# A change to a kernel

A Trainium2 kernel in raw Bass. Each change is traced through the code before it is run; then its result is given, and at the end why.

## The inputs

From the reference program:

~~~python
D_MODEL = 1024
BATCH = 1
SEQ = 256
DEPTH = 2
N_A_LAYERS = DEPTH // 2
N_B_LAYERS = DEPTH - N_A_LAYERS
DN_ALPHA = (2.0 * DEPTH) ** 0.25
DN_BETA = (8.0 * DEPTH) ** -0.25
LN_EPS = 1e-5
HEAD_NORM_EPS = 1e-6
MIX_WIDTH = D_MODEL
MEM_LEN = 256
MEM_HEADS = 4
MEM_HEAD_DIM = D_MODEL // 16
MEM_WIDTH = MEM_HEADS * MEM_HEAD_DIM
GLA_HEADS = 4
GLA_DV = (MIX_WIDTH - MEM_WIDTH) // GLA_HEADS
GLA_DK = GLA_DV // 2
GLA_GATE_RANK = 16
GLA_TAU = 16.0
GLA_CHUNK = 64
GLA_QK_WIDTH = GLA_HEADS * GLA_DK
GLA_V_WIDTH = GLA_HEADS * GLA_DV
DIL_PAIRS = ((128, 1), (512, 4), (2048, 16))
DIL_GROUPS = len(DIL_PAIRS)
DIL_SLOTS = 6
DIL_HEAD_DIM = (MIX_WIDTH - MEM_WIDTH) // DIL_SLOTS
DIL_BLOCK = 128
DIL_Q_WIDTH = DIL_GROUPS * DIL_SLOTS * DIL_HEAD_DIM
DIL_KV_WIDTH = DIL_SLOTS * DIL_HEAD_DIM
PEER_N_KEYS = 128
PEER_EXPERTS = PEER_N_KEYS * PEER_N_KEYS
PEER_HEADS = 8
PEER_TOPK = 16
PEER_QDIM = 256
PEER_HALF = PEER_QDIM // 2
PEER_TOKEN_BLOCK = 128
A_IN_WIDTH = A_M1
def setup_inputs(seed=0):
    out = dict(first_inputs(seed))
    for name, value in second_inputs(seed + 1).items():
        if name != "x":
            out[name + "_2"] = value
    return out
def setup_inputs(seed=0):
    import zlib
    import numpy as np
    out = dict(_drawn_inputs(seed))
    spreads = {}
    factors = {'a_b_gate': 6.52,
     'a_norm_g': 4.709,
     'nsa_cmp_pos_k_2': 24.504,
     'nsa_cmp_pos_v_2': 24.417,
     'nsa_cmp_w1_k_2': 3.265,
     'nsa_cmp_w2_k_2': 3.28,
     'moe_b_grp_2': 25.906,
     'moe_b_rt_2': 20.159}
    for name, (base, spread) in spreads.items():
        noise = np.random.default_rng([zlib.crc32(name.encode()), seed]).standard_normal(out[name].shape)
        drawn = base * np.exp(spread * noise) if base else spread * noise
        out[name] = jnp.asarray(drawn.astype(out[name].dtype))
    for name, factor in factors.items():
        out[name] = (out[name] * factor).astype(out[name].dtype)
    return out
~~~

## The kernel

This version passes the check below. Parts that the changes do not touch are left out, as marked.

~~~python
from contextlib import ExitStack
import numpy as np
import concourse.bass as bass
from concourse import mybir
F32 = mybir.dt.float32
F32R = mybir.dt.float32r
F16 = mybir.dt.float16
I32 = mybir.dt.int32
U32 = mybir.dt.uint32
ALU = mybir.AluOpType
ACT = mybir.ActivationFunctionType
AX_X = mybir.AxisListType.X
T = 256
D = 1024
NEG = -1.0e30
ALPHA = float(np.float32((2.0 * 2) ** 0.25))
# ... lines 17 to 19 left out
TWO_PI_2 = float(np.float32(2 * np.pi - 6.28125))
TWO_PI_3 = float(2 * np.pi - 6.28125 - float(np.float32(2 * np.pi - 6.28125)))
MAGIC = 12582912.0
LATE = ("dil0", "dil1", "causal1", "sbadd", "scan", "glamask", "slots")
def constant_columns():
    p = np.arange(128)[:, None]
    c = np.arange(128)[None, :]
    cols = {}
    cols["ident"] = (p == c)
    cols["iota"] = np.broadcast_to(c, (128, 128))
    cols["causal"] = np.where(p >= c, 0.0, NEG)
    i0 = p
    i1 = p + 128
    j = np.arange(256)[None, :]
    def dil(i, jj):
        near = (i - jj >= 0) & (i - jj <= 128)
        by4 = (i - jj >= 0) & ((i - jj) % 4 == 0)
        by16 = (i - jj >= 0) & ((i - jj) % 16 == 0)
        return np.where(np.concatenate([near, by4, by16], axis=1), 0.0, NEG)
    cols["dil0"] = dil(i0, c)
    cols["dil1"] = dil(i1, j)
    cols["causal1"] = np.where(i1 >= j, 0.0, NEG)
    cols["tri"] = (p >= c)
    cols["ones"] = np.ones((128, 128))
    sb = np.concatenate([p < j, p < c], axis=1)
    cols["sbadd"] = np.where(sb, 0.0, NEG)
    cols["glamask"] = (p // 64 == c // 64) & (p <= c)
# ... lines 47 to 52 stand in the diff
    cols["cmp"] = np.concatenate([np.where(end <= i0, 0.0, NEG), np.where(end <= i1, 0.0, NEG)], axis=1)
    cols["cmpok"] = np.concatenate([i0 >= 31, i1 >= 31], axis=1)
    begin = np.concatenate([[0], np.cumsum(16 // np.arange(1, 16))])
    cols["rows"] = np.broadcast_to(np.concatenate([begin, np.diff(begin, prepend=0), np.arange(16)])[None, :], (128, 48))
    half = 32
    inv = np.float32(10000.0) ** (-np.arange(half, dtype=np.float32) / np.float32(half))
    cols["inv"] = np.broadcast_to(inv.astype(np.float32)[None, :], (128, 32))
    where, parts = {}, ([], [])
    at = [0, 0]
    for k, v in cols.items():
        v = np.ascontiguousarray(v, dtype=np.float32)
        a = int(k in LATE)
        where[k] = (at[a], v.shape[1])
        at[a] += v.shape[1]
        parts[a].append(v)
    return [np.concatenate(x, axis=1) for x in parts], where
class Signal:
    def __init__(self, sem):
        self.sem, self.n, self.value = sem, 0, {}
    def next(self, *names):
        self.n += 1
        for k in names:
            self.value[k] = self.n
        return self.sem, 1
    def at(self, name):
        return self.sem, self.value.get(name, 1) if COUNTING[0] else self.value[name]
    def now(self):
        return self.sem, self.n
# ... lines 81 to 83 left out
class Nothing:
# ... lines 85 to 87 left out
    scalar_tensor_tensor = tensor_reduce = reciprocal = tensor_tensor_reduce = tensor_tensor_scan = op
    bn_stats = bn_aggr = max = max_index = match_replace = copy_predicated = memset = op
    dma_start = preload_act_table_set = then_inc = wait_ge = op
class Engine:
    def __init__(self, e, name):
        self.e, self.name, self.seen, self.held = e, name, {}, {}
    def wait_ge(self, sem, value):
        if value > self.seen.get(id(sem), 0):
            self.seen[id(sem)] = value
            self.e.wait_ge(sem, value)
    def matmul(self, o, l, r, start, stop):
        return self.e.matmul(o, l, r, start=start, stop=stop)
    def transpose(self, o, i, ident):
        return self.e.transpose(o, i, ident)
    def activation(self, o, i, f, **k):
        return self.e.activation(o, i, f, **k)
# ... lines 104 to 109 left out
    def tensor_copy(self, o, i):
        return self.e.tensor_copy(o, i)
    def tensor_tensor(self, o, a, b, op):
        return self.e.tensor_tensor(o, a, b, op)
    def tensor_scalar(self, o, a, s1, s2, op0, op1=None):
        if op1 is None:
            return self.e.tensor_scalar(o, a, s1, None, op0)
        return self.e.tensor_scalar(o, a, s1, s2, op0, op1)
    def stt(self, o, a, s, b, op0, op1):
        return self.e.scalar_tensor_tensor(out=o, in0=a, scalar=s, in1=b, op0=op0, op1=op1)
    def reduce(self, o, i, op):
        return self.e.tensor_reduce(o, i, AX_X, op)
    def reciprocal(self, o, i):
        return self.e.reciprocal(o, i)
# ... lines 124 to 140 left out
    def memset(self, o, x):
        return self.e.memset(o, x)
    def dma_start(self, o, i, **k):
        return self.e.dma_start(o, i, **k)
def build(nc, io, out, consts, where):
    ctx = ExitStack()
    with ctx:
# ... lines 148 to 161 left out
        mix = big[:, 12288:14336].rearrange("p (t d) -> p t d", t=2)
# ... lines 163 to 165 left out
        scr = big[:, 16384:32768]
# ... lines 167 to 184 left out
        cw2 = sb("cw2", [128, 2, 64])
# ... lines 186 to 189 left out
        ps = ctx.enter_context(nc.psum_tensor("ps", [128, 8, 512], F32))
        psf = ps[:, :, :].rearrange("p a b -> p (a b)")
        def C(name, rows=128, a=0, b=None):
            at, w = where[name]
            return cst[0:rows, at + a:at + (w if b is None else b)]
        ident = C("ident")
        psum = Signal(sem("psum_complete"))
# ... lines 197 to 199 left out
        acted = Signal(sem("scalar_result"))
        vec = Signal(sem("vector_result"))
        gps = Signal(sem("pool_result"))
# ... lines 203 to 237 left out
        def round_half(act, name, h):
# ... lines 239 to 248 left out
            act.activation(h_, i_, ACT.Copy).then_inc(*hi.next((name, h)))
# ... lines 250 to 255 left out
        def rest_half(e, name, h):
            h_, l_, i_ = parts(name, h)
            e.wait_ge(*hi.at((name, h)))
            e.tensor_tensor(l_, i_, h_.bitcast(F32), ALU.subtract).then_inc(*lo.next((name, h)))
# ... lines 260 to 267 left out
        def bank(b, n=1):
            return psf[:, b * 512:(b + n) * 512]
        def take(pe, b, n=1):
            for i in range(b, b + n):
                for sig, key in pe.held.get(i, ()):
                    pe.wait_ge(*sig.at(key))
        def give(pe, b, *by):
            pe.held[b] = by
# ... lines 276 to 282 left out
        def busy(pe, n):
            take(pe, 7)
            pe.wait_ge(*gps.at("busy"))
            for _ in range(n):
                pe.matmul(bank(7), gk[:, 0, 0:128], gk[:, :, :].rearrange("p a t -> p (a t)"), True, True)
        def tp(pe, o, i):
            k = i.shape[0]
            return pe.transpose(o, i, C("ident", k, 0, k))
        def step(e, ins):
            sig = vec if e.name == "V" else acted if e.name == "A" else gps
            ins.then_inc(*sig.next())
            e.wait_ge(*sig.now())
# ... lines 295 to 312 left out
        def turn_act(act, key, q, b):
            hi_, _, pc = turned(q, b)
            act.wait_ge(*psum.at((key, q)))
            act.activation(hi_, pc, ACT.Copy).then_inc(*acted.next((key, q)))
        def turn_dve(dve, key, q, b):
            hi_, lo_, pc = turned(q, b)
            dve.wait_ge(*acted.at((key, q)))
            dve.tensor_tensor(lo_, pc, hi_.bitcast(F32), ALU.subtract).then_inc(*vec.next((key, q)))
        ROWS = [(h, t) for h in range(2) for t in range(2)]
        def Tcols(off, width, dst, rows=None):
            return dict(kind="T", off=off, width=width, t=None, dst=dst,
                        src=lambda pv: pv[0:rows or width, 0:T])
        def Nrows(off, width, dst, perm=False):
# ... lines 326 to 341 left out
        def project_pe(pe, p, pr, g, xk, beside):
            w = halves((pr["name"], g))
            outs = list(enumerate(pr["outs"]))
            def column(n, o, i):
                c = 4 * g + i
                pv = bank(out_bank(p, pr, n))
# ... lines 348 to 376 left out
        def project_out(e, p, pr):
            for n, o in enumerate(pr["outs"]):
# ... lines 379 to 381 left out
                if e.name == "V":
                    e.tensor_copy(o["dst"], o["src"](bank(out_bank(p, pr, n)))).then_inc(*vec.next((pr["name"], n)))
                else:
                    e.activation(o["dst"], o["src"](bank(out_bank(p, pr, n))), ACT.Copy).then_inc(*acted.next((pr["name"], n)))
# ... lines 386 to 443 left out
        def heads_step_pe(pe, name, jobs, plan, PT, Pm, s):
# ... lines 445 to 455 left out
            if 0 <= s - 3 < len(jobs):
# ... lines 457 to 460 left out
                if j.get("sum"):
                    pe.wait_ge(*gps.at((name, "sum", i)))
# ... lines 463 to 485 left out
        def heads_step_dve(dve, name, jobs, plan, PT, Pm, Sm, stat, s):
            if 0 <= s - 6 < len(jobs):
# ... lines 488 to 491 left out
                jobs[i]["store"](dve, bank(plan["out", i])[:, 0:E], stat(i)[:, 3:4]).then_inc(*vec.next((name, "stored", i)))
            if 0 <= s - 4 < len(jobs) and (s - 4) % 2 == 0:
# ... lines 494 to 497 left out
                dve.tensor_copy(PT(i)[0:n, 0:nk * 128], bank(plan["turn", i])[0:n, 0:nk * 128]).then_inc(
                    *vec.next((name, "copied", i)))
            if 0 <= s - 3 < len(jobs):
# ... lines 501 to 503 left out
                dve.reciprocal(s4[:, 3:4], s4[:, 2:3]).then_inc(*vec.next((name, "rs", i)))
                for f in jobs[i].get("factors", ()):
                    dve.wait_ge(*vec.now())
                    dve.tensor_tensor(s4[:, 3:4], s4[:, 3:4], f, ALU.mult).then_inc(*vec.next((name, "rs", i)))
            if 0 <= s - 1 < len(jobs):
                i = s - 1
                j, s4, tot = jobs[i], stat(i), total(jobs[i])
                pv = bank(plan["scores", i], (tot + 511) // 512)
# ... lines 512 to 514 left out
                if j["mask"] is not None:
                    dve.add_max(Sm(i)[:, 0:tot], pv[:, 0:tot], j["mask"], j["scale"], s4[:, 0:1]).then_inc(
                        *vec.next((name, "max", i)))
                else:
                    dve.reduce(s4[:, 0:1], pv[:, 0:tot], ALU.max).then_inc(*vec.next((name, "max", i)))
                dve.wait_ge(*vec.now())
                dve.tensor_scalar(s4[:, 1:2], s4[:, 0:1], -1.0 if j["mask"] is not None else -j["scale"], None,
                                  ALU.mult).then_inc(*vec.next((name, "neg", i)))
# ... lines 523 to 525 left out
        def heads_step_act(act, name, jobs, plan, PT, Pm, Sm, stat, s):
            if 0 <= s - 4 < len(jobs) and (s - 4) % 2 == 1:
# ... lines 528 to 533 left out
                act.activation(PT(i)[0:n, 0:nk * 128], bank(plan["turn", i])[0:n, 0:nk * 128], ACT.Copy).then_inc(
                    *acted.next((name, "copied", i)))
            if 0 <= s - 2 < len(jobs):
# ... lines 537 to 542 left out
                act.activation(Pm(i)[:, 0:tot], src[:, 0:tot], ACT.Exp, bias=s4[:, 1:2],
                               scale=1.0 if j["mask"] is not None else j["scale"], accum_out=s4[:, 2:3]).then_inc(
                                   *acted.next((name, "exp", i)))
        def heads_pool(pool, name, jobs, Pm):
            for i, j in enumerate(jobs):
# ... lines 548 to 551 left out
                for g in range(1, j["sum"]):
                    pool.wait_ge(*gps.now())
# ... lines 554 to 565 left out
        def rsqrt(dve, o, v, w, meanwhile=None):
# ... lines 567 to 571 left out
            for it in range(3):
# ... lines 573 to 577 left out
                for i in range(n):
                    oc, vc, wc = o[:, i:i + 1], v[:, i:i + 1], w[:, i:i + 1]
# ... lines 580 to 588 left out
                dve.wait_ge(*vec.now())
# ... lines 590 to 595 left out
        def norm_dve(dve, name, y, final=False):
# ... lines 597 to 599 left out
            for h, t in ROWS:
                dve.wait_ge(*psum.at((y, t, h)))
                dve.stt(part(t, h), xb[:, t, 512 * h:512 * h + 512], ALPHA, ps[:, 2 * t + h, :], ALU.mult, ALU.add).then_inc(
# ... lines 603 to 880 left out
                dve.tensor_scalar(bA[:, h, :], gate_bank(h), bgT[:, h:h + 1], None, ALU.add).then_inc(*vec.next(("gate", h)))
# ... lines 882 to 927 left out
        def mem_jobs(l, q, after, col0):
            jobs = []
            for h in range(4):
                o = 64 * (h % 2)
                for t in range(2):
                    dst = mix[:, t, col0 + 64 * h:col0 + 64 * h + 64]
                    jobs.append(dict(
                        q=q[o:o + 64, h // 2, t * 128:(t + 1) * 128], keys=[kmT[l][o:o + 64, h // 2, :]],
                        mask=None, scale=0.125, after=after,
                        vs=[vm[l][:, k, 64 * h:64 * h + 64] for k in range(2)],
                        store=lambda dve, pv, r, dst=dst: dve.tensor_scalar(dst, pv, r, None, ALU.mult)))
# ... lines 939 to 1014 left out
        def rows_pe(pe, t):
            sl = slice(t * 128, (t + 1) * 128)
            pe.wait_ge(*gps.at(("z", 1)))
# ... lines 1018 to 1066 left out
        def gla_finish(e, name, following):
# ... lines 1068 to 1084 left out
            if e.name == "V":
# ... lines 1086 to 1089 left out
                for h in range(4):
                    d = slice(192 * h, 192 * h + 192)
                    for t in range(2):
                        o = bank(gla_bank(t, h // 2))[:, 192 * (h % 2):192 * (h % 2) + 192]
                        e.stt(mix[:, t, d], o, rn[:, 4 * t + h:4 * t + h + 1], rA[:, t, d], ALU.mult, ALU.mult).then_inc(
# ... lines 1095 to 1135 left out
        both = range(2)
# ... lines 1137 to 1150 left out
        GATED = {n: 8 * sum(k == "gate" for k, _ in EVENTS[:EVENTS.index(("h", n))]) for n in range(128)}
# ... lines 1152 to 1170 left out
        def round_block(act, l, k):
# ... lines 1172 to 1175 left out
            act.activation(whi[:, k % 3, :], raw(name), ACT.Copy).then_inc(*hi.next(name))
# ... lines 1177 to 1183 left out
        def one_hots_dve(dve, l, m):
            i, H = m % 2, [128, 4, 128, 2]
            keys = iota2[:, :, :].unsqueeze(1).to_broadcast(H)
# ... lines 1187 to 1191 left out
            dve.tensor_tensor(ohA[:, i, :, :, :], keys, pairs(jT[:, 0, :]), ALU.is_equal).then_inc(*vec.next(("ohA", l, m)))
            if m >= 1:
                dve.wait_ge(*vec.at(("ohB", l, m - 1)))
            dve.tensor_tensor(ohE[:, :, :, :], keys, pairs(jT[:, 1, :]), ALU.is_equal).then_inc(*vec.next())
            dve.wait_ge(*vec.now())
# ... lines 1197 to 1210 left out
        def gates_act(act, l, m):
            act.wait_ge(*vec.at(("gated", l, m)))
            d = slice(DONE[m], 128)
            act.activation(area[:, d, 8 * m:8 * m + 8], gates_at(2 * (m % 2))[:, d, :], ACT.Copy,
                           scale=1.0 / 32768.0).then_inc(*acted.next(("gates", l, m)))
        def gates_dve(dve, l, m):
# ... lines 1217 to 1220 left out
            dve.stt(o, gates_at(2 * (m % 2))[:, d, :], 1.0 / 32768.0, o, ALU.mult, ALU.mult).then_inc(*vec.next(("gated", l, m)))
        def hidden_act(act, l, n):
            g, pv = GATED[n], ps[:, 6 + n % 2, 0:T]
# ... lines 1224 to 1249 left out
        def scores_out(e, l):
            for k, (t, n0) in enumerate(SCORES):
# ... lines 1252 to 1257 left out
                else:
                    e.activation(o, i, ACT.Copy).then_inc(*acted.next(("scores", l, t, n0)))
# ... lines 1260 to 1298 left out
        def gated_act(act, l, n):
# ... lines 1300 to 1304 left out
            act.activation(Ar[:, n % 4, 0, :], area[:, n, :], ACT.Copy).then_inc(*hi.next(("Ar", l, n)))
        def gated_dve(dve, l, n):
            dve.wait_ge(*hi.at(("Ar", l, n)))
            dve.tensor_tensor(Ar[:, n % 4, 1, :], area[:, n, :], Ar[:, n % 4, 0, :].bitcast(F32), ALU.subtract).then_inc(
                *lo.next(("Ar", l, n)))
        def peer_act(act, l, xk, following):
# ... lines 1311 to 1315 left out
            for kind, n in EVENTS:
                if kind == "h":
                    round_block(act, l, n + 3)
                    hidden_act(act, l, n)
                    if n in wide_at:
# ... lines 1321 to 1324 left out
                        act.activation(o, i.unsqueeze(3).to_broadcast(H16), ACT.Copy).then_inc(*acted.next(("wide", l, t, what)))
                    if n == 32:
                        for t in both:
                            act.wait_ge(*vec.at(("ex", l, t)))
                            act.activation(tb[t]["res"][:, 2, :, :], tb[t]["res"][:, 2, :, :], ACT.Exp).then_inc(
# ... lines 1330 to 1342 left out
        def peer_dve(dve, l, xk, following):
# ... lines 1344 to 1352 left out
            dve.wait_ge(*vec.now())
# ... lines 1354 to 1490 left out
        for h in range(6):
            for t in range(2):
                n = 128 * (t + 1)
                dst = mix[:, t, 128 * h:128 * h + 128]
                jobsB.append(dict(
                    q=[qD[:, 6 * g + h, t * 128:(t + 1) * 128] for g in range(3)],
                    keys=[kD[:, h, 0:n], kD[:, h, 0:n], kD[:, h, 0:n]], mask=dilm[t], scale=float(np.float32(128.0 ** -0.5)),
                    sum=3, vs=[vD[:, k, 128 * h:128 * h + 128] for k in range(t + 1)],
                    store=lambda dve, pv, r, dst=dst: dve.tensor_scalar(dst, pv, r, None, ALU.mult)))
# ... lines 1500 to 1526 left out
                dve.wait_ge(arrival(f"dil{t}"), 16)
            heads_dve(dve, "dil", jobsB, planB, PTB, PmB, SmB, statB)
            vec.close(("end", "dil"))
        def dil_pool(pool):
            gps.close(("end", "B"))
            join(pool, "B")
            heads_pool(pool, "dil", jobsB, PmB)
            gps.close(("end", "dil"))
        pr = scr[:, 0:5680].rearrange("p (t n) -> p t n", t=2)
        W2 = io["ab_w_in_2"][0]
        caus1 = scr[:, 14336:14592]
        qP = scr[:, 13312:14336].rearrange("p (n t) -> p n t", n=4)
        rts = [scr[:, o:o + 1024].rearrange("p (a n) -> p a n", a=4) for o in (6320, 15066)]
        kvc = scr[0:64, 7344:8368].rearrange("p (a n t) -> p a n t", a=2, n=2)
        ksP, kwP = scr[:, 8368:8624], scr[:, 8624:8880]
        qM = scr[:, 8880:9904].rearrange("p (n t) -> p n t", n=4)
        kM = scr[:, 9904:10928].rearrange("p (n t) -> p n t", n=4)
# ... lines 1544 to 1550 stand in the diff
        def cols(t, c, n=128):
            return pr[:, t, c:c + n]
        turns[0] = 0
        PROJ_N = (("a", 512, 512), ("b", 1024, 280), ("c", 0, 512), ("d", 1304, 512), ("e", 1816, 512), ("f", 2328, 512))
        projN = [projection("N" + name, W2, c0, n, Nrows(0, n, lambda t, c0=c0, n=n: cols(t, c0, n), name == "c")) for name, c0, n in PROJ_N]
        at_proj = {"abcdef"[k]: k for k in range(6)}
        def rows_in(name, t):
            return stored(projN, (at_proj[name], t))
        ROPES = {"a": ((512, 2), (768, 2)), "b": ((1024, 2),), "c": ((0, 8),), "d": ((1304, 8),), "e": ((1816, 8),)}
        ROPE_ORDER = [(name, k, t) for name in "abcde" for k in range(len(ROPES[name])) for t in range(2)]
        def rope_views(name, k, t):
            c0, nh = ROPES[name][k]
            hv = pr[:, t, c0:c0 + 64 * nh].rearrange("p (h a f) -> p h a f", h=nh, a=2)
            co = csn[:, t, 0, :].unsqueeze(1).to_broadcast([128, nh, 32])
            si = csn[:, t, 1, :].unsqueeze(1).to_broadcast([128, nh, 32])
            r4 = [rts[t][:, i, 0:32 * nh].rearrange("p (h f) -> p h f", h=nh) for i in range(4)]
            return hv[:, :, 0, :], hv[:, :, 1, :], co, si, r4
# ... lines 1568 to 1570 left out
        def rope_pool(pool, name):
            for k in range(len(ROPES[name])):
                for t in range(2):
# ... lines 1574 to 1578 left out
                    pool.tensor_tensor(r4[2], x2, co, ALU.mult).then_inc(*gps.next())
                    pool.tensor_tensor(r4[3], x1, si, ALU.mult).then_inc(*gps.next(("rope", name, k, t)))
        def rope_dve(dve, name):
            for k in range(len(ROPES[name])):
                for t in range(2):
# ... lines 1584 to 1588 left out
                    dve.wait_ge(*vec.now())
                    dve.wait_ge(*gps.at(("rope", name, k, t)))
                    dve.tensor_tensor(x1, r4[0], r4[1], ALU.subtract).then_inc(*vec.next())
                    dve.tensor_tensor(x2, r4[2], r4[3], ALU.add).then_inc(*vec.next(("rope", name, k, t)))
        TURNS = {}
        for t in range(2):
            s = slice(t * 128, (t + 1) * 128)
            TURNS["kvc", t] = (kvc[:, :, :, s], [(t, c + 64 * n, 64) for c in (512, 640) for n in range(2)], 64)
            TURNS["qP", t] = (qP[:, :, s], [(t, 128 * n, 128) for n in range(4)], 128)
            TURNS["qM", t] = (qM[:, :, s], [(t, 1304 + 128 * n, 128) for n in range(4)], 128)
            TURNS["kM", t] = (kM[:, :, s], [(t, 1816 + 128 * n, 128) for n in range(4)], 128)
        TURNS["ksP", 0] = (ksP, [(t, 768, 128) for t in range(2)], 128)
        TURNS["kwP", 0] = (kwP, [(t, 1024, 128) for t in range(2)], 128)
        TURN_AT = {("kvc", 0): (4, "V"), ("kvc", 1): (5, "A"), ("ksP", 0): (6, "V"), ("kwP", 0): (7, "A"),
                   ("qP", 0): (2, "V"), ("qP", 1): (3, "A"), ("qM", 0): (6, "V"), ("qM", 1): (7, "A"),
                   ("kM", 0): (2, "V"), ("kM", 1): (3, "A")}
        TURN_ROPE = {"kvc": "a", "ksP": "a", "kwP": "b", "qP": "c", "qM": "d", "kM": "e"}
        def turns_pe(pe, *which):
            for name in which:
                dst, srcs, rows = TURNS[name]
                b, on = TURN_AT[name]
                take(pe, b)
                rope = TURN_ROPE[name[0]]
                for k in range(len(ROPES[rope])):
                    for t in range(2):
                        pe.wait_ge(*vec.at(("rope", rope, k, t)))
                        need(pe, rows_in(rope, t))
                for i, (t, c, n) in enumerate(srcs):
                    ins = tp(pe, bank(b)[0:rows, 128 * i:128 * i + 128], cols(t, c, n))
                ins.then_inc(*psum.next(("turn", *name)))
                give(pe, b, (vec if on == "V" else acted, ("turn", *name)))
        def turns_out(e, *which):
            for name in which:
                dst, srcs, rows = TURNS[name]
                b, on = TURN_AT[name]
                if on != e.name:
                    continue
                pv = bank(b)[0:rows, 0:128 * len(srcs)]
                if len(dst.shape) == 3:
                    pv = pv.rearrange("p (n t) -> p n t", n=len(srcs))
                elif len(dst.shape) == 4:
                    pv = pv.rearrange("p (a n t) -> p a n t", a=2, n=2)
                e.wait_ge(*psum.at(("turn", *name)))
                if on == "V":
                    e.tensor_copy(dst, pv).then_inc(*vec.next(("turn", *name)))
                else:
                    e.activation(dst, pv, ACT.Copy).then_inc(*acted.next(("turn", *name)))
        def pos_pe(pe):
            pe.wait_ge(arrival("cposk"), 16)
            pe.wait_ge(arrival("cposv"), 16)
            take(pe, 7)
            for a in range(2):
                ins = tp(pe, bank(7)[0:64, 32 * a:32 * a + 32], cpos[:, a, :])
            ins.then_inc(*psum.next("pos"))
            give(pe, 7, (vec, "pos"))
# ... lines 1644 to 1646 left out
        def cmp_load(sp, a):
            w1 = io[("nsa_cmp_w1_k_2", "nsa_cmp_w1_v_2")[a]][0].rearrange("(l d) c -> d l c", d=64)
            for i in range(4):
                load(sp, ("cmp", a, i), lambda r: [(r[0:64, :].rearrange("p (l c) -> p l c", l=8), w1[:, 8 * i:8 * i + 8, :])],
                     (psum, ("cmp", a)))
        def cmp_dve(dve, a):
            for t in range(2):
                dve.wait_ge(*(vec, acted)[t].at(("turn", "kvc", t)))
            dve.wait_ge(*vec.at("pos"))
            if a == 1:
                dve.wait_ge(*psum.at(("cmp", 0)))
            for l1 in range(2):
                src = kvc[:, a, :, :].rearrange("p k (n l) -> p l k n", l=16)[:, :, :, l1:l1 + 15]
                dve.tensor_tensor(flatv[:, 16 * l1:16 * l1 + 16, :, :], src,
                                  posT[:, a, 16 * l1:16 * l1 + 16].unsqueeze(2).unsqueeze(3).to_broadcast([64, 16, 2, 15]),
                                  ALU.add).then_inc(*vec.next(("flat", a, l1)))
        def cmp_pe(pe, a):
            b = 7 - a
            take(pe, b)
            pe.wait_ge(*vec.at(("flat", a, 1)))
            for l in range(32):
                pe.wait_ge(*ready["cmp", a, l // 8])
                w = raw(("cmp", a, l // 8))[0:64, :].rearrange("p (l c) -> p l c", l=8)
                ins = pe.matmul(bank(b)[:, 0:30], w[:, l % 8, :], flatv[:, l, :, :].rearrange("p k n -> p (k n)"),
                                l == 0, l == 31)
            ins.then_inc(*psum.next(("cmp", a)))
            give(pe, b, (acted, ("cmp", a)))
        def cmp_act(act, a):
# ... lines 1675 to 1682 stand in the diff
        def compressed_pe(pe):
            pe.wait_ge(arrival("cw2v"), 16)
            pe.wait_ge(*gps.at(("pad", 1)))
            for a in range(2):
                pe.wait_ge(*acted.at(("cmp", a)))
            for k in range(2):
# ... lines 1689 to 1704 stand in the diff
            act.activation(gts, pr[:, :, 1280:1304], ACT.Exp, scale=-1.0).then_inc(*acted.next("factors"))
        def factors_dve(dve):
            dve.wait_ge(*acted.at("factors"))
            step(dve, dve.tensor_scalar(gts, gts, 1.0, None, ALU.add))
            dve.reciprocal(gts, gts).then_inc(*vec.next("factors"))
        HOOKS_N = {
            "S": {4: [lambda e: cmp_load(e, 0)], 6: [lambda e: cmp_load(e, 1)]},
            "P": {3: [lambda e: turns_pe(e, ("kvc", 0), ("kvc", 1), ("ksP", 0)), pos_pe],
# ... lines 1713 to 1728 stand in the diff
            o = 64 * kv
# ... lines 1730 to 1744 stand in the diff
                                      factors=(gate(i),), vs=[pr[:, k, vc + 64 * kv:vc + 64 * kv + 64] for k in range(t + 1)],
                                      store=added))
        for h in range(8):
            o = 64 * (h % 2)
            for t in range(2):
                n = 128 * (t + 1)
                dst = mix[:, t, 512 + 64 * h:576 + 64 * h]
                jobsN.append(dict(q=qM[o:o + 64, h // 2, t * 128:(t + 1) * 128], keys=[kM[o:o + 64, h // 2, 0:n]],
                                  mask=(C("causal"), caus1)[t], scale=0.125,
                                  vs=[pr[:, k, 2328 + 64 * h:2392 + 64 * h] for k in range(t + 1)],
                                  store=lambda dve, pv, r, dst=dst: dve.tensor_scalar(dst, pv, r, None, ALU.mult)))
        planN = bank_plan(jobsN, [0])
        PTN, PmN, SmN, statN = heads_buffers(11264, 256)
        def nsa_pe(pe):
            project_all(pe, projN, "x4", 0, HOOKS_N["P"])
            psum.close(("end", "N"))
            busy(pe, 4)
            join(pe, "N")
            heads_pe(pe, "nsa", jobsN, planN, PTN, PmN)
            psum.close(("end", "nsa"))
        def nsa_act(act):
# ... lines 1766 to 1770 left out
            heads_act(act, "nsa", jobsN, planN, PTN, PmN, SmN, statN)
            acted.close(("end", "nsa"))
        def nsa_dve(dve):
# ... lines 1774 to 1777 left out
            heads_dve(dve, "nsa", jobsN, planN, PTN, PmN, SmN, statN)
            vec.close(("end", "nsa"))
        def nsa_pool(pool):
# ... lines 1781 to 1784 left out
            gps.close(("end", "N"))
            join(pool, "N")
            gps.close(("end", "nsa"))
# ... lines 1788 to 1844 left out
        def moe_pe(pe, l, xk):
# ... lines 1846 to 1869 left out
            pe.matmul(o[:, 8:12], C("ones"), oh1[:, 1, :], False, True).then_inc(*psum.next(("rank", l)))
            give(pe, 2, (vec, ("rank", l)))
            busy(pe, 14)
            for c in range(8):
                b = PERM[c]
                take(pe, b, 2)
                for t in both_t:
                    pe.wait_ge(*vec.at(("P", l, t)))
                    pe.wait_ge(*lo.at(("xrow", l, t)))
                    for a in range(2):
                        x = xrow[:, t, a, 128 * c:128 * c + 128]
                        first, final = t == 0 and a == 0, t == 1 and a == 1
# ... lines 1882 to 1995 left out
        def moe_act(act, l, xk):
            late(act, "slots", slots)
            act.wait_ge(*vec.at((xk, "x", 3, 1)))
            for t in both_t:
                act.activation(xrow[:, t, 0, :], xb[:, t, :], ACT.Copy).then_inc(*hi.next(("xrow", l, t)))
            act.wait_ge(*psum.at(("logits", l)))
            act.activation(lgT, ps[0:20, 0, 0:T], ACT.Copy).then_inc(*acted.next(("logits", l)))
            for c in range(8):
                act.wait_ge(*psum.at(("perm", l, c)))
                act.activation(xsr[:, 0, c, :], bank(PERM[c], 2)[:, 0:640], ACT.Copy).then_inc(*acted.next(("xs", l, c)))
# ... lines 2006 to 2008 left out
            act.activation(e4, e4, ACT.Exp).then_inc(*acted.next(("e4", l)))
            act.wait_ge(*vec.at(("w2", l)))
            act.activation(w2, w2, ACT.Exp).then_inc(*acted.next(("w2", l)))
            round_unit(act, ("ex", l, 0, 2))
            for i in range(20):
# ... lines 2014 to 2025 left out
                act.activation(Ar[:, i % 2, 0, :], bank(5)[:, 0:256], ACT.Copy).then_inc(*hi.next(("Am", l, i)))
# ... lines 2027 to 2030 left out
        def sums_act(act, l, b):
# ... lines 2032 to 2034 left out
            for d in range(2):
                act.wait_ge(*psum.at(("ys", l, b, d)))
                act.activation(ysr[:, b % 2, 0, 512 * d:512 * d + 512], bank(ys_bank(b, d)), ACT.Copy).then_inc(
                    *hi.next(("ys", l, b, d)))
        def sums_dve(dve, l, b):
            for d in range(2):
                dve.wait_ge(*hi.at(("ys", l, b, d)))
                dve.tensor_tensor(ysr[:, b % 2, 1, 512 * d:512 * d + 512], bank(ys_bank(b, d)),
                                  ysr[:, b % 2, 0, 512 * d:512 * d + 512].bitcast(F32), ALU.subtract).then_inc(
                                      *lo.next(("ys", l, b, d)))
        def moe_dve(dve, l, xk):
            def wide(a, n=4):
                return a.to_broadcast([128, 2, n])
            def first(o, v, top):
                step(dve, dve.tensor_tensor(eq, v, wide(top), ALU.is_equal))
                step(dve, dve.tensor_scalar(eq, eq, -100.0, 100.0, ALU.mult, ALU.add))
                step(dve, dve.tensor_tensor(eq, eq, it4, ALU.add))
                step(dve, dve.reduce(idx, eq, ALU.min))
                return dve.tensor_tensor(o, it4, wide(idx), ALU.is_equal)
            it4 = C("iota", 128, 0, 4).unsqueeze(1).to_broadcast([128, 2, 4])
            row4 = C("iota", 128, 0, 4)
            for t in both_t:
                dve.wait_ge(*hi.at(("xrow", l, t)))
                dve.tensor_tensor(xrow[:, t, 1, :], xb[:, t, :], xrow[:, t, 0, :].bitcast(F32), ALU.subtract).then_inc(
# ... lines 2059 to 2067 left out
            first(oh1, g4, m_).then_inc(*vec.next(("oh", l)))
# ... lines 2069 to 2076 left out
            dve.stt(gi[:, 1:4], row4[:, 0:3], most, row4[:, 0:3], ALU.is_ge, ALU.add).then_inc(*vec.next(("gi", l)))
# ... lines 2078 to 2083 left out
            dve.tensor_tensor(rk, bank(2)[:, 0:8].rearrange("p (t n) -> p t n", t=2),
                              base.unsqueeze(1).to_broadcast([128, 2, 4]), ALU.add).then_inc(*vec.next(("rank", l)))
            dve.wait_ge(*vec.now())
# ... lines 2087 to 2091 left out
            for c in range(8):
                dve.wait_ge(*acted.at(("xs", l, c)))
                dve.tensor_tensor(xsr[:, 1, c, :], bank(PERM[c], 2)[:, 0:640], xsr[:, 0, c, :].bitcast(F32),
                                  ALU.subtract).then_inc(*vec.next(("xs", l, c)))
                if c == 3:
                    dve.tensor_tensor(e4, g4, wide(m_), ALU.subtract).then_inc(*vec.next(("e4", l)))
# ... lines 2098 to 2108 left out
            dve.tensor_tensor(w2, m2, m1, ALU.subtract).then_inc(*vec.next(("w2", l)))
            for t in both_t:
                dve.tensor_scalar(diag[:, t, :], C("ident"), place[:, t, :], None, ALU.mult).then_inc(*vec.next(("diag", l)))
# ... lines 2112 to 2127 left out
            for i in range(20):
# ... lines 2129 to 2138 left out
                if i == 0:
                    dve.wait_ge(*psum.at(("srow", l)))
                    for k in range(5):
                        dve.tensor_scalar(PT01[:, k, :], bank(2)[:, 0:T], C("slotp", 128, k, k + 1), None, ALU.is_equal).then_inc(
# ... lines 2143 to 2146 left out
                dve.tensor_tensor(Ar[:, i % 2, 1, :], bank(5)[:, 0:256], Ar[:, i % 2, 0, :].bitcast(F32),
                                  ALU.subtract).then_inc(*lo.next(("Am", l, i)))
# ... lines 2149 to 2174 left out
        def stick_step_pe(pe, s):
            h = s - 3
            if 0 <= h < 16:
                b, e = 6 + h % 2, sbe[h % 4]
                pv = bank(b)
# ... lines 2180 to 2183 left out
                pe.matmul(pv[:, 256:384], C("tri"), e[:, 256:384], True, True).then_inc(*psum.next(("sbc", h)))
                give(pe, b, (vec, ("sbw", h)))
            h = s
            if h < 16:
                b, o, n = 4 + h % 2, 64 * (h % 2), h // 2
                pv = bank(b)
# ... lines 2190 to 2192 left out
                pe.matmul(pv[:, 256:384], kS[o:o + 64, n, 128:256], qS[o:o + 64, n, 128:256], True, True).then_inc(
                    *psum.next(("sbz", h)))
                give(pe, b, (vec, ("sbz", h)))
        def stick_step_dve(dve, s):
            h = s - 2
            if 0 <= h < 16:
                e = sbe[h % 4]
                dve.wait_ge(*acted.at(("sbl", h)))
                dve.stt(e, sbz[h], 0.0, e, ALU.max, ALU.add).then_inc(*vec.next(("sbp", h)))
            h = s - 3
            if 0 <= h < 16:
                dve.wait_ge(*psum.at(("sbc", h)))
                dve.tensor_tensor(sbz[h], sbz[h], bank(6 + h % 2)[:, 0:384], ALU.subtract).then_inc(*vec.next(("sbw", h)))
            h = s
            if h < 16:
                dve.wait_ge(arrival("sbadd"), 16)
                dve.wait_ge(*psum.at(("sbz", h)))
                dve.stt(sbz[h], bank(4 + h % 2)[:, 0:384], 0.125, sbadd, ALU.mult, ALU.add).then_inc(*vec.next(("sbz", h)))
        def stick_step_act(act, s):
            h = s - 4
            if 0 <= h < 16:
                act.wait_ge(*vec.at(("sbw", h)))
                act.activation(sbz[h], sbz[h], ACT.Exp).then_inc(*acted.next(("sbw", h)))
# ... lines 2216 to 2226 left out
        def stick_rows(e, g):
            b = 4 + g % 2
            mark = (vec if rows_on[g] == "V" else acted, ("sbr", g))
            if e.name == "P":
                take(e, b)
                need(e, stored(projS, (4 + g // 2, 0), (4 + g // 2, 1)))
                for i in range(4):
                    h = 4 * g + i
                    pv, w, d = bank(b), sbz[h], slice(64 * h, 64 * h + 64)
# ... lines 2236 to 2241 left out
            elif e.name == rows_on[g]:
# ... lines 2243 to 2246 left out
                else:
                    e.activation(o, i, ACT.Copy).then_inc(*acted.next(("sbr", g)))
# ... lines 2249 to 2473 left out
~~~

## The check

Each version is built for the chip and then run in the instruction-level simulator with its race detector on. The run must end, and the outputs must be finite and agree with the reference within bounds. A version can fail by a data race, a semaphore race, a deadlock, NaN or inf, wrong values, a read of memory that it has not written, or a refusal by the build. The simulator fills memory that was never written with NaN and refuses most reads of bytes that still belong to an earlier tile.

## Change 1, to the kernel above

~~~diff
--- before.py
+++ after.py
@@ -47,6 +47,7 @@
     cols["scan"] = np.broadcast_to(j % 64 != 0, (128, 256))
     cols["slots"] = np.broadcast_to(np.arange(1, 641)[None, :], (128, 640))
     cols["slotp"] = 1 + p + 128 * np.arange(5)[None, :]
+    cols["eighths"] = (p // 16 == np.arange(8)[None, :])
     cols["half"] = np.concatenate([p < 64, p >= 64], axis=1)
     n = np.arange(15)[None, :]
     end = 16 * n + 31
@@ -1544,7 +1545,11 @@
         flatv = scr[0:64, 10928:11888].rearrange("p (l k n) -> p l k n", l=32, k=2)
         hidg = scr[:, 14592:14652].rearrange("p (a k n) -> p a k n", a=2, k=2)
         kcC = scr[:, 14652:14682].rearrange("p (k n) -> p k n", k=2)
-        vcC = scr[0:15, 14682:14810].rearrange("p (k e) -> p k e", k=2)
+        cP = scr[:, 11888:12144].rearrange("p (t h n) -> p t h n", t=2, h=8)
+        cPT = scr[:, 12144:12400].rearrange("p (t q) -> p t q", t=2)
+        cV = scr[:, 12400:12912].rearrange("p (h e) -> p h e", h=8)
+        hid8 = scr[:, 12912:13040]
+        cmax8, csum8, cf8 = [scr[:, 13040 + 16 * i:13056 + 16 * i].rearrange("p (t h) -> p t h", t=2) for i in range(3)]
         w2pad = scr[:, 14810:15066].rearrange("p (k e) -> p k e", k=2)
         gts = st[:, 192:240].rearrange("p (t n) -> p t n", t=2)
         posT = st[0:64, 0:64].rearrange("p (a l) -> p a l", a=2)
@@ -1675,8 +1680,16 @@
             act.wait_ge(*psum.at(("cmp", a)))
             act.activation(hidg[:, a, :, :].rearrange("p k n -> p (k n)"), bank(7 - a)[:, 0:30], ACT.Gelu_apprx_tanh).then_inc(
                 *acted.next(("cmp", a)))
+            if a == 1:
+                act.wait_ge(*acted.at(("cmp", 1)))
+                act.wait_ge(*gps.at("cpad"))
+                o = hid8.rearrange("p (k i n) -> p k i n", k=2, i=4)[:, :, :, 0:15]
+                act.activation(o, hidg[:, 1, :, :].unsqueeze(2).to_broadcast([128, 2, 4, 15]), ACT.Copy).then_inc(
+                    *acted.next("hid8"))
         def pad_pool(pool):
             pool.wait_ge(arrival("cw2k"), 16)
+            pool.memset(hid8, 0.0).then_inc(*gps.next())
+            pool.memset(scr[:, 11888:12144], 0.0).then_inc(*gps.next("cpad"))
             step(pool, pool.memset(w2pad, 0.0))
             for k in range(2):
                 pool.tensor_copy(w2pad[:, k, 64 * k:64 * k + 64], cw2[:, 0, :]).then_inc(*gps.next(("pad", k)))
@@ -1689,16 +1702,75 @@
                 take(pe, 4 + k)
                 pe.matmul(bank(4 + k)[:, 0:15], w2pad[:, k, :], hidg[:, 0, k, :], True, True).then_inc(*psum.next(("kc", k)))
                 give(pe, 4 + k, (vec, ("kc", k)))
-                take(pe, 6 + k)
-                pe.matmul(bank(6 + k)[0:15, 0:64], hidg[:, 1, k, :], cw2[:, 1, :], True, True).then_inc(*psum.next(("vc", k)))
-                give(pe, 6 + k, (vec, ("vc", k)))
+            take(pe, 6)
+            pe.wait_ge(*acted.at("hid8"))
+            pe.matmul(bank(6)[:, 0:64], hid8, cw2[:, 1, :], True, True).then_inc(*psum.next("cV"))
+            give(pe, 6, (vec, "cV"))
         def compressed_dve(dve):
             for k in range(2):
                 dve.wait_ge(*psum.at(("kc", k)))
                 dve.tensor_copy(kcC[64 * k:64 * k + 64, k, :], bank(4 + k)[64 * k:64 * k + 64, 0:15]).then_inc(
                     *vec.next(("kc", k)))
-                dve.wait_ge(*psum.at(("vc", k)))
-                dve.tensor_copy(vcC[:, k, :], bank(6 + k)[0:15, 0:64]).then_inc(*vec.next(("vc", k)))
+            dve.wait_ge(*psum.at("cV"))
+            dve.tensor_tensor(cV, bank(6)[:, 0:64].unsqueeze(1).to_broadcast([128, 8, 64]),
+                              C("eighths").unsqueeze(2).to_broadcast([128, 8, 64]), ALU.mult).then_inc(*vec.next("cV"))
+        def cscores_pe(pe):
+            take(pe, 2)
+            for k in range(2):
+                pe.wait_ge(*vec.at(("kc", k)))
+            for t in range(2):
+                pe.wait_ge(*(vec, acted)[t].at(("turn", "qP", t)))
+                for h in range(8):
+                    o, at = 64 * (h // 4), 128 * t + 16 * h
+                    ins = pe.matmul(bank(2)[:, at:at + 15], qP[o:o + 64, h % 4, t * 128:(t + 1) * 128], kcC[o:o + 64, h // 4, :],
+                                    True, True)
+            ins.then_inc(*psum.next("cscores"))
+            give(pe, 2, (vec, "cscores"))
+        def cscores_dve(dve):
+            S = [128, 2, 8, 15]
+            v = cP[:, :, :, 0:15]
+            sc = bank(2)[:, 0:256].rearrange("p (t h n) -> p t h n", t=2, h=8)[:, :, :, 0:15]
+            dve.wait_ge(*gps.at("cpad"))
+            dve.wait_ge(*psum.at("cscores"))
+            for t in range(2):
+                dve.stt(v[:, t], sc[:, t], 0.125, C("cmp", 128, 15 * t, 15 * t + 15).unsqueeze(1).to_broadcast(S[:1] + S[2:]),
+                        ALU.mult, ALU.add).then_inc(*vec.next("cscores"))
+            dve.wait_ge(*vec.now())
+            step(dve, dve.reduce(cmax8, v, ALU.max))
+            dve.tensor_tensor(v, v, cmax8.unsqueeze(3).to_broadcast(S), ALU.subtract).then_inc(*vec.next("cshift"))
+        def cexp_act(act):
+            act.wait_ge(*vec.at("cshift"))
+            act.activation(cP[:, :, :, 0:15], cP[:, :, :, 0:15], ACT.Exp).then_inc(*acted.next("cexp"))
+        def cshares_dve(dve):
+            v = cP[:, :, :, 0:15]
+            dve.wait_ge(*acted.at("cexp"))
+            step(dve, dve.reduce(csum8, v, ALU.add))
+            step(dve, dve.reciprocal(cf8, csum8))
+            dve.wait_ge(*vec.at("factors"))
+            step(dve, dve.tensor_tensor(cf8, cf8, gts[:, :, 0:24:3], ALU.mult))
+            step(dve, dve.tensor_tensor(cf8, cf8, C("cmpok").unsqueeze(2).to_broadcast([128, 2, 8]), ALU.mult))
+            dve.tensor_tensor(v, v, cf8.unsqueeze(3).to_broadcast([128, 2, 8, 15]), ALU.mult).then_inc(*vec.next("cshares"))
+        def crows_pe(pe):
+            take(pe, 6)
+            pe.wait_ge(*vec.at("cshares"))
+            for t in range(2):
+                ins = tp(pe, bank(6)[:, 128 * t:128 * t + 128], cP[:, t, :, :].rearrange("p h n -> p (h n)"))
+            ins.then_inc(*psum.next("cturned"))
+            give(pe, 6, (vec, "cturned"))
+        def crows_dve(dve):
+            dve.wait_ge(*psum.at("cturned"))
+            dve.tensor_copy(cPT, bank(6)[:, 0:256].rearrange("p (t q) -> p t q", t=2)).then_inc(*vec.next("cturned"))
+        def cout_pe(pe):
+            pe.wait_ge(*vec.at("cturned"))
+            pe.wait_ge(*vec.at("cV"))
+            for t in range(2):
+                take(pe, 2 + t)
+                pe.matmul(bank(2 + t), cPT[:, t, :], cV.rearrange("p h e -> p (h e)"), True, True).then_inc(*psum.next(("cout", t)))
+                give(pe, 2 + t, (acted, ("cout", t)))
+        def cout_act(act):
+            for t in range(2):
+                act.wait_ge(*psum.at(("cout", t)))
+                act.activation(mix[:, t, 0:512], bank(2 + t), ACT.Copy).then_inc(*acted.next(("cout", t)))
         def factors_act(act):
             for t in range(2):
                 need(act, rows_in("b", t))
@@ -1713,16 +1785,17 @@
                   5: [lambda e: cmp_pe(e, 0), lambda e: turns_pe(e, ("kwP", 0))],
                   7: [lambda e: cmp_pe(e, 1), lambda e: turns_pe(e, ("qP", 0), ("qP", 1))],
                   9: [lambda e: turns_pe(e, ("qM", 0), ("qM", 1)), compressed_pe],
-                  11: [lambda e: turns_pe(e, ("kM", 0), ("kM", 1))]},
+                  10: [cscores_pe],
+                  11: [lambda e: turns_pe(e, ("kM", 0), ("kM", 1)), crows_pe, cout_pe]},
             "A": {3: [lambda e: turns_out(e, ("kvc", 1)), factors_act], 5: [lambda e: cmp_act(e, 0), lambda e: turns_out(e, ("kwP", 0))],
                   7: [lambda e: cmp_act(e, 1), lambda e: turns_out(e, ("qP", 1))], 9: [lambda e: turns_out(e, ("qM", 1))],
-                  11: [lambda e: turns_out(e, ("kM", 1))]},
+                  10: [cexp_act], 11: [lambda e: turns_out(e, ("kM", 1)), cout_act]},
             "V": {1: [lambda e: rope_dve(e, "a")],
                   3: [lambda e: rope_dve(e, "b"), lambda e: turns_out(e, ("kvc", 0), ("ksP", 0)), pos_dve, factors_dve],
                   4: [lambda e: cmp_dve(e, 0)], 5: [lambda e: rope_dve(e, "c")], 6: [lambda e: cmp_dve(e, 1)],
                   7: [lambda e: rope_dve(e, "d"), lambda e: turns_out(e, ("qP", 0))],
                   9: [lambda e: rope_dve(e, "e"), lambda e: turns_out(e, ("qM", 0)), compressed_dve],
-                  11: [lambda e: turns_out(e, ("kM", 0))]}}
+                  10: [cscores_dve], 11: [cshares_dve, lambda e: turns_out(e, ("kM", 0)), crows_dve]}}
         jobsN = []
         for h in range(8):
             kv = h // 4
@@ -1730,15 +1803,11 @@
             for t in range(2):
                 q = qP[o:o + 64, h % 4, t * 128:(t + 1) * 128]
                 dst = mix[:, t, 64 * h:64 * h + 64]
-                def first(dve, pv, r, dst=dst):
-                    return dve.tensor_scalar(dst, pv, r, None, ALU.mult)
                 def added(dve, pv, r, dst=dst):
                     dve.wait_ge(*vec.now())
                     return dve.stt(dst, pv, r, dst, ALU.mult, ALU.add)
                 def gate(i, t=t, h=h):
                     return gts[:, t, 3 * h + i:3 * h + i + 1]
-                jobsN.append(dict(q=q, keys=[kcC[o:o + 64, kv, :]], mask=C("cmp", 128, 15 * t, 15 * t + 15), scale=0.125,
-                                  factors=(C("cmpok", 128, t, t + 1), gate(0)), vs=[vcC[:, kv, :]], store=first))
                 n = 128 * (t + 1)
                 for i, kP, vc in ((1, ksP, 896), (2, kwP, 1152)):
                     jobsN.append(dict(q=q, keys=[kP[o:o + 64, 0:n]], mask=(C("causal"), caus1)[t], scale=0.125,
~~~

### Trace

1. Hunks, in order.
 - Constants: `cols["eighths"]`, [128,8], not in `LATE`.
 - Layout: `vcC` goes. New in `scr`: `cP` 11888:12144, `cPT` 12144:12400, `cV` 12400:12912, `hid8` 12912:13040, and `cmax8`/`csum8`/`cf8` at 13040, 13056 and 13072, ending at 13088.
 - `cmp_act`: for a == 1, copies `hidg` into `hid8`. `pad_pool`: two memsets, key "cpad".
 - `compressed_pe`/`compressed_dve`: the two "vc" matmuls become one "cV" in bank 6.
 - New functions: cscores (bank 2), cexp, cshares, crows (bank 6), cout (banks 2 and 3, then `mix[:, t, 0:512]` by ScalarE).
 - Hooks: new key 10 on P, A and V; additions at 11.
 - `jobsN`: 16 compressed jobs and `first` removed.

2. Do the new ranges overlap anything live in this phase? `flatv` ends at 11888 and `qP` begins at 13312; `kM` ends at 10928; `rts` are 6320:7344 and 15066:16090. Nothing printed lies in 11888:13088 except the heads buffers from `heads_buffers(11264, 256)`. `nsa_pe` and `nsa_pool` print `join(..., "N")` before the heads. The corresponding ScalarE and VectorE lines are left out.

3. `hid8` layout. `"p (k i n)"` with k=2, i=4 gives n=16, so column 64k+16i+n equals 16h+n for h=4k+i. Its source `hidg[:, 1, k, n]` is broadcast over i, giving head h the data of kv=h//4. The matmul with `cw2[:, 1, :]` makes row 16h+n, 64 wide, in bank 6. Multiplying by `eighths` keeps row p only in block h=p//16, so `cV` is block diagonal. First row 0 goes to h=0, row 70 to h=4, row 127 (n=15, zero) to h=7. The pad columns come from `pool.memset(hid8, 0.0)`, and `act.wait_ge(*gps.at("cpad"))` covers that earlier Pool increment under the in-order Pool queue. The same-engine read of `hidg` is closed by `act.wait_ge(*acted.at(("cmp", 1)))`.

4. Scores. For h=0: o=0, qP rows 0:64, slot 0, kcC rows 0:64, slot 0. For h=5: o=64, slot 1, `kcC[64:128, 1]`. For h=7, t=1: columns 240:255. `kcC` was written exactly at `[64*k:64*k+64, k]`, so no unwritten row is read. `sc` takes 0:15 of each 16, so unwritten PSUM columns are skipped.

5. Softmax. `stt` forms 0.125·s + mask. For a row below 31 every entry is -1e30, the maximum is -1e30, the difference 0, the exponential 1, the sum 15, and `cmpok` makes the factor 0. No NaN arises. `gts[:, :, 0:24:3]` selects 3h, which is `gate(0)`. Pads of `cP` stay 0 from the memset, since every later write uses 0:15. The stt-to-reduce, reduce-to-subtract and factor reads each have a `vec` wait or `step`.

6. Operand legality. VectorE instructions here take at most one tensor from PSUM: `bank(6)` with `eighths`, `sc` with the mask. Three free dimensions in `tensor_tensor` match `flatv`'s [64,16,2,15]. Pool touches only SBUF. Writes to PSUM are by TensorE alone. `bank(2 + t)` is 512 fp32, one bank.

7. Output. `cPT[:, t, :]` is [(h n), q], `cV` is [(h n), 512], so the product is query by 64h+e, which matches the old `dst` columns. The two remaining jobs per (h,t) both use `added`, which reads `dst` written by `cout_act`. The order from ScalarE to VectorE rests on the VectorE join, whose lines are left out; `acted.close` and the printed joins on two engines suggest the same shape.

8. Waiting chain at 10 and 11. PE 10 waits `kc` (V 9) and `turn qP` (V 7, A 7), and increments `cscores`. V 10 then gives `cshift`, A 10 gives `cexp`, V 11 gives `cshares`. PE 11 first issues kM turns: `take(2)` waits `("vec","cscores")`, done at V 10. Then `crows_pe` takes bank 6, held by "cV" from V 9. V 11 runs cshares, `turns_out` kM 0, then `crows_dve`. `cout_pe` takes 2 (kM 0 by V) and 3 (kM 1 by A 11, before `cout_act`). No cycle among these.

9. Could `cpad` at A 7 close a cycle? Formerly only PE 9 waited on Pool's pad. Now ScalarE waits earlier. If `pad_pool` followed `rope_pool` for "e", Pool would wait for projection e while ScalarE, which may store some of e, is stuck at 7. The order inside `nsa_pool` is left out, so this stays open as a risk.

10. Bank 2 at hook 10. Rope "c" (projection 2) at V 5 shows that hook 2p+1 follows projection p, so hook 10 lies between the two halves of projection 5. `project_pe` walks `c = 4 * g + i`, so its sums are open across that point. Is bank 2 one of its banks? `out_bank` is left out. The old turns used 2 and 3 only at 7 and 11, which fits odd projections in 2,3 but also fits a layout where 2 and 3 are spare. If bank 2 held projection 5, the `True` start would clear its bits and lose half a sum. The printed lines do not settle it.

11. Row tiles. h=3 uses partitions 0:64 and h=4 uses 64:128, both writing bank 2. The Trainium skill's PSUM page says different row tiles may not access one bank at the same time, and that software must keep them apart; no wait stands between these. On silicon that is a hazard. Both are on the TensorE queue, and the tensor engine page has matmuls start and complete in program order, though it lets such tiles overlap. Whether the simulator's detector flags it is not stated.

12. Removed names: "vc" waits, `vcC` and `first` vanish together with their readers. The early memsets of `scr` share the position of the existing `w2pad` memset in `pad_pool`.

13. Weighing. The arithmetic, layouts and printed waits all close. Open are the bank of projection 5, the row tiles in bank 2 (a conflict), and Pool's order (deadlock), each resting on an unseen line or an unstated checker rule. The riskiest new access is the write of bank 2 at hook 10, closed for earlier holders by `take(pe, 2)`. On the printed lines a pass is the likelier forecast, with wrong values the leading alternative.

Verdict before the run: it passes the check (chance of passing: 62 in 100).

### Result

The version failed with a data race.

~~~text
PsumBankConflict: PSUM bank conflict (core 0): PE WRITE(ps) and the earlier PE WRITE(ps) both use PSUM bank 2, partitions 0-31, and nothing orders them: the earlier instruction is PE instruction #13439 and engine PE is only synchronized with PE instructions through #13410. PSUM collision: two Tensor Engine matmuls from different row tiles (stationary operands at SBUF partitions 0 and 64, tiling mode 64x128) write the same PSUM bank quadrant (partitions 0-127 and 0-127) without ordering. The PE array runs different row tiles of one tiling mode concurrently; on trn2 this is NRT error 1004 (PSUM_COLLISION) at 4 or more fp32 columns per matmul and silently wrong sums at 1-2 columns.
Prior Instruction I-28910 :  PE Matmult out=[dt.float32@ps_set+1072:[[4096, 128], [1, 15]]] in=[dt.float32@big_set+31036:[[32768, 64], [1, 15]], dt.float32@big_set+30464:[[32768, 64], [1, 128]]] start_tensor_calc=True stop_tensor_calc=True tile_size=(64, 128) tile_position=(0, 0) 
Current Instruction I-28911 :  PE Matmult out=[dt.float32@ps_set+1088:[[4096, 128], [1, 15]]] in=[dt.float32@big_set+2128203:[[32768, 64], [1, 15]], dt.float32@big_set+2126848:[[32768, 64], [1, 128]]] start_tensor_calc=True stop_tensor_calc=True tile_size=(64, 128) tile_position=(64, 0) 
~~~

## Trying a fix

Step 11 found this fault: the message's outputs at ps_set+1072 and +1088 are bank 2 columns 48 and 64, so h=3 and h=4 of t=0, at row tiles 0 and 64. The same crossing recurs backwards from t=0, h=7 to t=1, h=0.

~~~diff
--- before.py
+++ after.py
@@ -1719,11 +1719,14 @@
             for k in range(2):
                 pe.wait_ge(*vec.at(("kc", k)))
-            for t in range(2):
-                pe.wait_ge(*(vec, acted)[t].at(("turn", "qP", t)))
-                for h in range(8):
-                    o, at = 64 * (h // 4), 128 * t + 16 * h
-                    ins = pe.matmul(bank(2)[:, at:at + 15], qP[o:o + 64, h % 4, t * 128:(t + 1) * 128], kcC[o:o + 64, h // 4, :],
-                                    True, True)
-            ins.then_inc(*psum.next("cscores"))
+            for k in range(2):
+                if k:
+                    pe.wait_ge(*psum.now())
+                for t in range(2):
+                    pe.wait_ge(*(vec, acted)[t].at(("turn", "qP", t)))
+                    for h in range(4 * k, 4 * k + 4):
+                        o, at = 64 * k, 128 * t + 16 * h
+                        ins = pe.matmul(bank(2)[:, at:at + 15], qP[o:o + 64, h % 4, t * 128:(t + 1) * 128], kcC[o:o + 64, k, :],
+                                        True, True)
+                ins.then_inc(*psum.next("cscores"))
             give(pe, 2, (vec, "cscores"))
         def cscores_dve(dve):
~~~

All eight matmuls of row tile 0 now come first, and a wait on the last one's completion separates them from the eight of row tile 64. The key "cscores" ends on the second increment, which VectorE awaits. The wait looks back only, so it closes no cycle. Bank 2 during projection 5 and the order of Pool's work rest on left-out lines and remain the main risks. Chance of passing: 77 in 100.

The patched version passed the check.

The run confirms the cause and that bank 2 at hook 10 and Pool's order pass the check; the patched version was not run on a chip. The patch cures the fault: with `k` outermost, the row tile changes once, behind a wait on PE's own earlier matmul. It gives up the overlap of the two row tiles, nothing else of the change. The regrouping and the wait were tested only together. The printed lines show no other place to mend.

## Why change 1 failed

The rule that decides the case stands in the message and in the Trainium skill's PSUM page: different row tiles of one tiling mode may not write one bank and quadrant at the same time, disjoint columns or not, and software must order them. The page reports error 1004 at four or more fp32 columns, and these matmuls write 15, so the fault is real on the chip as well.

Before the change each compressed head was a job of its own in `jobsN`, with `q` and `keys` sliced at one `o`. Its bank came from `bank_plan`, which is left out, so the protection was likely the hand-over of banks between jobs.

The trace in hindsight. Step 11 found the pair and the rule, then set them aside: "Whether the simulator's detector flags it is not stated." The check as printed names data races but not bank conflicts; the result shows that the detector raises such a conflict and that it counts as a data race. But the check runs with the race detector on and the page calls unordered row tiles a measured collision, so the finding should have turned the forecast to a failure. Program order of matmuls gives no relief: it fixes the order of their starts and ends, but, as step 11 itself says, different row tiles still overlap.

Step 13 then weighed this certain conflict as one of three unsettled risks, and called bank 2 "closed for earlier holders by `take(pe, 2)`", which orders earlier holders only, not the sixteen matmuls among themselves. Its statement that the printed waits all close was false, since no wait stands between the row tiles, and so was its forecast of a pass, with wrong values as the leading alternative. Step 6 checked bank size and writer engine but not row tiles.

The doubts of steps 9 and 10 are not borne out: the patched version keeps the "cpad" wait and still writes bank 2 at hook 10, and it passed.

To carry over. When a change packs several matmuls with K of 64 or less into one PSUM bank, list the start partition of each one's SBUF operands: two different row tiles of one tiling mode that write one bank and quadrant with no wait between them can collide, even at disjoint columns and on one queue.
